# A change to a kernel

A Trainium2 kernel in Tile. Each change is traced through the code before it is run; then its result is given, and at the end why.

## The reference

~~~python
import numpy as np
def setup_inputs():
    return {
        "x": np.random.randn(8192, 8192).astype(np.float32),
        "k": 1,
    }
def reference(x: np.ndarray, k: int) -> np.ndarray:
    return np.rot90(x, k)
import numpy as _np_drawn
_drawn = setup_inputs
def setup_inputs():
    _np_drawn.random.seed(146725708)
    return _drawn()
~~~

## The kernel

This version passes the check below.

~~~python
import copy
import concourse.bass as bass
import concourse.tile as tile
from concourse import mybir
P = 128
R = 1024
T = R // P
W = 4096
G = 4
J = W // (G * P)
CH = G * P
F = G * R
SLOTS = T * J - 1
END = T // 2
H = 2
LAND = 2
OUTS = 3
LINE = 1024
HEAD = 224
def whole_reads(nc):
    for fn in nc.m.functions:
        for block in fn.blocks:
            for n, ins in enumerate(block.instructions):
                if not isinstance(ins, mybir.InstDMACopy):
                    continue
                src = ins.ins[0]
                ap = [list(d) for d in src.ap]
                if len(ap) == 3 and ap[2][0] == 1 and ap[1][0] == ap[2][1]:
                    ap = [ap[0], [1, 1], [1, ap[1][1] * ap[2][1]]]
                    block.instructions[n] = copy.replace(
                        ins,
                        ins=[copy.replace(src, ap=ap)],
                        ant_dge_precooked=False,
                    )
def slot(kk, t, j):
    at = t * J + j if kk % 2 == 0 else J + t + j * T
    return (at + kk // 2 * (J + 1)) % SLOTS
def kernel_body(tc: tile.TileContext, x: bass.AP, k: bass.AP, out: bass.AP):
    nc = tc.nc
    assert k == 1, f"only k=1 supported, got {k}"
    nc.at_finalize(whole_reads)
    N, M = x.shape
    dt = x.dtype
    macros = [(r0, c0) for r0 in range(0, N, R) for c0 in range(0, M, W)]
    KK = len(macros)
    n_out = KK * J
    n_load = KK * T
    assert T == J
    outs = [(kk, range(T), [j]) for kk in range(KK - 1) for j in range(J)]
    wide = T // END
    for t in range(0, T, END):
        for j in range(0, J, wide):
            outs.append((KK - 1, range(t, t + END), range(j, j + wide)))
    assert len(outs) == n_out
    order = [(kk, a, b) for kk in range(KK) for a in range(T) for b in range(J)]
    for i, (kk, t, j) in enumerate(order):
        if i >= SLOTS:
            pk, pj, pt = order[i - SLOTS]
            assert slot(kk, t, j) == slot(pk, pt, pj)
    with tc.tile_critical():
        head = nc.alloc_sbuf_tensor("head", [P, HEAD], dt)
        ident, scratch = head[:, :P], head[:, P : P + 1]
        bufs = [nc.alloc_sbuf_tensor(f"buf{i}", [P, F], dt) for i in range(LAND + OUTS)]
        ring = nc.alloc_sbuf_tensor("ring", [P, SLOTS * CH], dt)
        for b in bufs:
            assert nc.lookup_mloc(b).addr % LINE == 0
        ps = [
            nc.alloc_psum_tensor(f"ps{h}", [P, F // H], mybir.dt.float32)
            for h in range(H)
        ]
        s_id = nc.alloc_semaphore("s_id")
        s_land = [nc.alloc_semaphore(f"s_land{i}") for i in range(LAND + OUTS)]
        s_store = [nc.alloc_semaphore(f"s_store{i}") for i in range(LAND + OUTS)]
        s_rev = nc.alloc_semaphore("s_rev")
        s_first = nc.alloc_semaphore("s_first")
        s_half = nc.alloc_semaphore("s_half")
        s_ev = nc.alloc_semaphore("s_ev")
        def load_buf(m):
            if m < T:
                return m % (LAND + OUTS)
            return LAND + 2 if m == T else (m - T - 1) % LAND
        def out_buf(n):
            e = n - (n_out - J)
            if e < 0:
                return LAND + (n + 1) % OUTS
            ends = [load_buf(n_load - 2)]
            ends += [LAND + (n_out - J + i + 1) % OUTS for i in range(OUTS)]
            ends += [load_buf(n_load - 1)]
            return ends[e % len(ends)]
        pieces, rev = {}, {}
        done = 0
        for m in range(n_load):
            kk, t = divmod(m, T)
            got = []
            if m >= T:
                full = (s_half, H * (m - T + 1))
                first = (s_first, m - T + 2)
            else:
                full = None
                first = (s_first, 1) if t == T - 1 else None
            begin = wide if kk == KK - 1 else 1
            cuts = [0, begin, J - 1, J] if t == T - 1 else [0, J - 1, J]
            if m < T - 1:
                cuts = [0, J]
            for lo, hi in zip(cuts[:-1], cuts[1:]):
                got.append((lo, hi, first if hi == J else full if lo == 0 else None))
                done += 1
                for j in range(lo, hi):
                    rev[m, j] = done
            pieces[m] = got
        def runs(kk, t, lo, hi):
            at = [slot(kk, t, j) for j in range(lo, hi)]
            i = 0
            while i < len(at):
                n = 1
                step = at[i + 1] - at[i] if i + 1 < len(at) else 1
                if step > 0:
                    while i + n < len(at) and at[i + n] - at[i + n - 1] == step:
                        n += 1
                else:
                    step = 1
                yield lo + i, n, at[i], step
                i += n
        def load(e, m):
            r0, c0 = macros[m // T]
            b = load_buf(m)
            e.dma_start(
                out=bufs[b][:], in_=x[r0 + m % T * P : r0 + (m % T + 1) * P, c0 : c0 + W]
            ).then_inc(s_land[b], 16)
        def uses_before(n_or_m, buf):
            return sum(buf(i) == buf(n_or_m) for i in range(n_or_m))
        for m in range(LAND + OUTS):
            load(nc.sync, m)
        with nc.Block() as block:
            @block.gpsimd
            def _(e):
                e.memset(ident, 0.0).then_inc(s_id, 1)
                e.wait_ge(s_id, 1)
                e.affine_select(
                    out=ident,
                    in_=ident,
                    compare_op=mybir.AluOpType.not_equal,
                    fill=1.0,
                    base=0,
                    pattern=[[-1, P]],
                    channel_multiplier=1,
                ).then_inc(s_id, 1)
            @block.sync
            def _(e):
                for m in range(LAND + OUTS, n_load):
                    last = [i for i in range(m) if load_buf(i) == load_buf(m)]
                    e.wait_ge(s_rev, rev[last[-1], J - 1])
                    load(e, m)
                for b in range(LAND + OUTS):
                    n = sum(out_buf(i) == b for i in range(n_out))
                    if n:
                        e.wait_ge(s_store[b], 16 * n)
            @block.vector
            def _(e):
                for m in range(n_load):
                    kk, t = divmod(m, T)
                    b = load_buf(m)
                    a = bufs[b][:].rearrange("p (j c) -> p j c", c=CH)
                    e.wait_ge(s_land[b], 16 * (uses_before(m, load_buf) + 1))
                    for lo, hi, wait in pieces[m]:
                        if wait:
                            e.wait_ge(*wait)
                        for j, n, at, step in runs(kk, t, lo, hi):
                            v = ring[:, at * CH : (at + (n - 1) * step + 1) * CH]
                            i = e.tensor_copy(
                                out=bass.AP(
                                    tensor=v.tensor,
                                    offset=v.offset,
                                    ap=[v.ap[0], [step * CH, n], [1, CH]],
                                ),
                                in_=a[:, j : j + n, ::-1],
                            )
                        i.then_inc(s_rev, 1)
            @block.tensor
            def _(e):
                seen = {}
                def wait(sem, n):
                    if seen.get(sem, 0) < n:
                        seen[sem] = n
                        e.wait_ge(sem, n)
                e.wait_ge(s_id, 2)
                for n, (kk, ts, js) in enumerate(outs):
                    blocks = [(j, g) for j in reversed(js) for g in range(G)]
                    half = len(blocks) // H
                    rows = len(ts) * P
                    def transpose(t, b):
                        j, g = blocks[b]
                        if n:
                            wait(s_ev, H * (n - 1) + b // half + 1)
                        wait(s_rev, rev[kk * T + t, j])
                        at = slot(kk, t, j) * CH + g * P
                        f = b % half * rows + (t - ts[0]) * P
                        i = e.transpose(
                            ps[b // half][:, f : f + P], ring[:, at : at + P], ident
                        )
                        if t == ts[-1] and b % half == half - 1:
                            i.then_inc(s_half, 1)
                        elif t == ts[0] and b == len(blocks) - 1:
                            i.then_inc(s_first, 1)
                    order = [(t, b) for b in range(len(blocks)) for t in ts]
                    if js[0] == 0:
                        order.sort()
                    for t, b in order:
                        transpose(t, b)
            @block.scalar
            def _(e):
                e.wait_ge(s_id, 2)
                e.copy(scratch, ident[:, :1])
                for n, (kk, ts, js) in enumerate(outs):
                    r0, c0 = macros[kk]
                    rows = len(ts) * P
                    b = out_buf(n)
                    for h in range(H):
                        if h == 0:
                            stores = uses_before(n, out_buf)
                            loads = [i for i in range(n_load) if load_buf(i) == b]
                            if stores:
                                e.wait_ge(s_store[b], 16 * stores)
                            elif loads:
                                e.wait_ge(s_rev, rev[loads[-1], J - 1])
                        e.wait_ge(s_half, H * n + h + 1)
                        e.copy(
                            bufs[b][:, h * F // H : (h + 1) * F // H], ps[h][:]
                        ).then_inc(s_ev, 1)
                    top = M - c0 - (js[-1] + 1) * CH
                    e.wait_ge(s_ev, H * (n + 1))
                    e.dma_start(
                        out=out[
                            top : top + len(js) * CH, r0 + ts[0] * P : r0 + ts[0] * P + rows
                        ].rearrange("(g m) f -> m g f", m=P),
                        in_=bufs[b][:].rearrange("m (g f) -> m g f", f=rows),
                    ).then_inc(s_store[b], 16)
_INS = ['x', 'k']
_OUTS = [((8192, 8192), 'float32')]
_NUMBERS = {'k': 1}
def kernel(**inputs):
    import numpy as _np
    import concourse.bacc as _bacc
    import concourse.tile as _tile
    from concourse import mybir as _mybir
    from concourse.bass_utils import run_bass_kernel_spmd as _run
    nc = _bacc.Bacc("TRN2", target_bir_lowering=False, num_devices=1)
    arrays, args = {}, []
    for name in _INS:
        if name in _NUMBERS:
            args.append(_NUMBERS[name])
            continue
        a = _np.ascontiguousarray(inputs[name])
        if a.dtype.kind in "iu":
            a = a.astype(_np.int64)
        arrays[f"in_{name}_dram"] = a
        args.append(nc.dram_tensor(f"in_{name}_dram", a.shape, _mybir.dt.from_np(a.dtype), kind="ExternalInput").ap())
    for i, (shape, dtype) in enumerate(_OUTS):
        dt = _mybir.dt.from_np(_np.dtype(dtype))
        args.append(nc.dram_tensor(f"out_{i}_dram", shape, dt, kind="ExternalOutput").ap())
    with _tile.TileContext(nc) as tc:
        kernel_body(tc, *args)
    r = _run(nc, [arrays], core_ids=[0])
    got = tuple(r.results[0][f"out_{i}_dram"] for i in range(len(_OUTS)))
    return got[0]
~~~

## The check

Each version is built for the chip and then run in the instruction-level simulator with its race detector on. The run must end, and the outputs must be finite and agree with the reference within bounds. A version can fail by a data race, a semaphore race, a deadlock, NaN or inf, wrong values, a read of memory that it has not written, or a refusal by the build. The simulator fills memory that was never written with NaN and refuses most reads of bytes that still belong to an earlier tile. Tile gives a tile its slot at its first write; tiles of one tag take their slots in the order in which the code first writes them, while other ready work may be reordered; a deadlock over slots is found when the kernel is built.

## Change 1, to the kernel above

~~~diff
--- before.py
+++ after.py
@@ -15,8 +15,11 @@
 H = 2
 LAND = 2
 OUTS = 3
-LINE = 1024
-HEAD = 224
+FEW = 28
+SPLIT = 4
+EIGHTH = 32
+LINE = 256
+HEAD = 160
 def whole_reads(nc):
     for fn in nc.m.functions:
         for block in fn.blocks:
@@ -52,6 +55,20 @@
         for j in range(0, J, wide):
             outs.append((KK - 1, range(t, t + END), range(j, j + wide)))
     assert len(outs) == n_out
+    kk, ts, js = outs.pop()
+    ends = [js[-1], js[0]]
+    assert len(js) == 2 and END * P * H * G == F
+    few = [(ends[0], i * 2 * FEW, FEW) for i in range(H * G)]
+    rest = [(ends[0], H * G * 2 * FEW, CH - H * G * 2 * FEW)]
+    outs.append((kk, ts, js, [few[:G], few[G:]]))
+    outs.append((kk, ts, js, [[(ends[1], g * P, P) for g in range(G)], rest]))
+    n_out += 1
+    n_few = n_out - 2
+    def halves(n):
+        if len(outs[n]) == 4:
+            return outs[n][3]
+        blocks = [(j, g * P, P) for j in reversed(outs[n][2]) for g in range(G)]
+        return [blocks[: len(blocks) // H], blocks[len(blocks) // H :]]
     order = [(kk, a, b) for kk in range(KK) for a in range(T) for b in range(J)]
     for i, (kk, t, j) in enumerate(order):
         if i >= SLOTS:
@@ -62,6 +79,7 @@
         ident, scratch = head[:, :P], head[:, P : P + 1]
         bufs = [nc.alloc_sbuf_tensor(f"buf{i}", [P, F], dt) for i in range(LAND + OUTS)]
         ring = nc.alloc_sbuf_tensor("ring", [P, SLOTS * CH], dt)
+        extra = nc.alloc_sbuf_tensor("extra", [P, END * (CH - H * G * 2 * FEW)], dt)
         for b in bufs:
             assert nc.lookup_mloc(b).addr % LINE == 0
         ps = [
@@ -75,16 +93,17 @@
         s_first = nc.alloc_semaphore("s_first")
         s_half = nc.alloc_semaphore("s_half")
         s_ev = nc.alloc_semaphore("s_ev")
+        s_few = nc.alloc_semaphore("s_few")
         def load_buf(m):
             if m < T:
                 return m % (LAND + OUTS)
             return LAND + 2 if m == T else (m - T - 1) % LAND
         def out_buf(n):
-            e = n - (n_out - J)
+            e = n - (KK * J - J)
             if e < 0:
                 return LAND + (n + 1) % OUTS
             ends = [load_buf(n_load - 2)]
-            ends += [LAND + (n_out - J + i + 1) % OUTS for i in range(OUTS)]
+            ends += [LAND + (KK * J - J + i + 1) % OUTS for i in range(OUTS)]
             ends += [load_buf(n_load - 1)]
             return ends[e % len(ends)]
         pieces, rev = {}, {}
@@ -151,8 +170,28 @@
                     last = [i for i in range(m) if load_buf(i) == load_buf(m)]
                     e.wait_ge(s_rev, rev[last[-1], J - 1])
                     load(e, m)
+                kk, ts, js, _ = outs[n_few]
+                b = out_buf(n_few)
+                top = M - macros[kk][1] - (js[-1] + 1) * CH
+                left = macros[kk][0] + ts[0] * P
+                rows = len(ts) * P
+                e.wait_ge(s_ev, H * (n_few + 1))
+                for at in (0, EIGHTH):
+                    for d in range(SPLIT):
+                        first = top + at // EIGHTH * FEW + d
+                        e.dma_start(
+                            out=bass.AP(
+                                tensor=out.tensor,
+                                offset=out[first : first + 1, left : left + 1].offset,
+                                ap=[[SPLIT * M, FEW // SPLIT], [2 * FEW * M, H * G], [1, rows]],
+                            ),
+                            in_=bufs[b][at + d : at + FEW : SPLIT].rearrange(
+                                "m (g f) -> m g f", f=rows
+                            ),
+                        ).then_inc(s_few, 16)
+                e.wait_ge(s_few, 16 * (2 * SPLIT + 1))
                 for b in range(LAND + OUTS):
-                    n = sum(out_buf(i) == b for i in range(n_out))
+                    n = sum(out_buf(i) == b and i != n_few for i in range(n_out))
                     if n:
                         e.wait_ge(s_store[b], 16 * n)
             @block.vector
@@ -165,6 +204,21 @@
                     for lo, hi, wait in pieces[m]:
                         if wait:
                             e.wait_ge(*wait)
+                        if kk == KK - 1 and t >= END and lo == J - 1:
+                            v = ring[:, slot(kk, t, lo) * CH :][:, :CH]
+                            i = e.tensor_copy(
+                                out=v.rearrange("p (g c) -> p g c", c=EIGHTH)[:, :, :FEW],
+                                in_=a[:, lo, CH - H * G * 2 * FEW :].rearrange(
+                                    "p (g c) -> p g c", c=FEW
+                                )[:, ::-1, ::-1],
+                            )
+                            width = CH - H * G * 2 * FEW
+                            i = e.tensor_copy(
+                                out=extra[:, (t - END) * width : (t - END + 1) * width],
+                                in_=a[:, lo, width - 1 :: -1],
+                            )
+                            i.then_inc(s_rev, 1)
+                            continue
                         for j, n, at, step in runs(kk, t, lo, hi):
                             v = ring[:, at * CH : (at + (n - 1) * step + 1) * CH]
                             i = e.tensor_copy(
@@ -184,57 +238,77 @@
                         seen[sem] = n
                         e.wait_ge(sem, n)
                 e.wait_ge(s_id, 2)
-                for n, (kk, ts, js) in enumerate(outs):
-                    blocks = [(j, g) for j in reversed(js) for g in range(G)]
-                    half = len(blocks) // H
+                for n, (kk, ts, js, *_) in enumerate(outs):
+                    parts = halves(n)
                     rows = len(ts) * P
-                    def transpose(t, b):
-                        j, g = blocks[b]
+                    def transpose(t, h, b):
+                        j, off, width = parts[h][b]
                         if n:
-                            wait(s_ev, H * (n - 1) + b // half + 1)
+                            wait(s_ev, H * (n - 1) + h + 1)
                         wait(s_rev, rev[kk * T + t, j])
-                        at = slot(kk, t, j) * CH + g * P
-                        f = b % half * rows + (t - ts[0]) * P
-                        i = e.transpose(
-                            ps[b // half][:, f : f + P], ring[:, at : at + P], ident
-                        )
-                        if t == ts[-1] and b % half == half - 1:
+                        at = slot(kk, t, j) * CH + off
+                        f = b * rows + (t - ts[0]) * P
+                        v = ring[:, at : at + width]
+                        if n == n_few:
+                            width = 2 * EIGHTH
+                            at = slot(kk, t, j) * CH + b * width + h * G * width
+                            v = ring[:, at : at + width]
+                        elif n > n_few and h:
+                            at = (t - ts[0]) * width
+                            v = extra[:, at : at + width]
+                        i = e.transpose(ps[h][:width, f : f + P], v, ident)
+                        if t == ts[-1] and b == len(parts[h]) - 1:
                             i.then_inc(s_half, 1)
-                        elif t == ts[0] and b == len(blocks) - 1:
+                        elif t == ts[0] and h == H - 1 and b == len(parts[h]) - 1:
                             i.then_inc(s_first, 1)
-                    order = [(t, b) for b in range(len(blocks)) for t in ts]
+                    order = [
+                        (t, h, b) for h in range(H) for b in range(len(parts[h])) for t in ts
+                    ]
                     if js[0] == 0:
                         order.sort()
-                    for t, b in order:
-                        transpose(t, b)
+                    for t, h, b in order:
+                        transpose(t, h, b)
             @block.scalar
             def _(e):
                 e.wait_ge(s_id, 2)
                 e.copy(scratch, ident[:, :1])
-                for n, (kk, ts, js) in enumerate(outs):
+                for n, (kk, ts, js, *_) in enumerate(outs):
                     r0, c0 = macros[kk]
+                    parts = halves(n)
                     rows = len(ts) * P
                     b = out_buf(n)
                     for h in range(H):
                         if h == 0:
-                            stores = uses_before(n, out_buf)
+                            before = uses_before(n, out_buf)
                             loads = [i for i in range(n_load) if load_buf(i) == b]
-                            if stores:
-                                e.wait_ge(s_store[b], 16 * stores)
+                            if before:
+                                e.wait_ge(s_store[b], 16 * before)
                             elif loads:
                                 e.wait_ge(s_rev, rev[loads[-1], J - 1])
                         e.wait_ge(s_half, H * n + h + 1)
+                        width = 2 * EIGHTH if n == n_few else parts[h][0][2]
+                        f = len(parts[h]) * rows
                         e.copy(
-                            bufs[b][:, h * F // H : (h + 1) * F // H], ps[h][:]
+                            bufs[b][:width, h * F // H : h * F // H + f], ps[h][:width, :f]
                         ).then_inc(s_ev, 1)
+                    if n == n_few:
+                        continue
                     top = M - c0 - (js[-1] + 1) * CH
+                    col = r0 + ts[0] * P
                     e.wait_ge(s_ev, H * (n + 1))
-                    e.dma_start(
-                        out=out[
-                            top : top + len(js) * CH, r0 + ts[0] * P : r0 + ts[0] * P + rows
-                        ].rearrange("(g m) f -> m g f", m=P),
-                        in_=bufs[b][:].rearrange("m (g f) -> m g f", f=rows),
-                    ).then_inc(s_store[b], 16)
+                    stores = [(top, 0, F // rows, P)]
+                    if n > n_few:
+                        j, off, width = parts[1][0]
+                        stores = [(top + CH, 0, G, P), (top + off, G, 1, width)]
+                    for first, at, g, width in stores:
+                        e.dma_start(
+                            out=out[first : first + g * width, col : col + rows].rearrange(
+                                "(g m) f -> m g f", m=width
+                            ),
+                            in_=bufs[b][:width, at * rows : (at + g) * rows].rearrange(
+                                "m (g f) -> m g f", f=rows
+                            ),
+                        ).then_inc(s_few if g == 1 else s_store[b], 16)
 _INS = ['x', 'k']
 _OUTS = [((8192, 8192), 'float32')]
 _NUMBERS = {'k': 1}
~~~

### Trace

1. The diff in order:
 - Constants: FEW=28, SPLIT=4, EIGHTH=32; LINE 1024 to 256; HEAD 224 to 160.
 - `outs`: the last entry becomes two, with block lists; `n_out`=129, `n_few`=127; `halves` is new.
 - New SBUF tensor `extra`; new semaphore `s_few`; `out_buf` is anchored on `KK * J`.
 - Sync: eight DMAs from the `n_few` buffer, plus new final waits.
 - Vector: a special pair of copies for kk=15, t>=4, j=7, into `ring` and `extra`.
 - Tensor: blocks of variable width, `ps[h][:width]`.
 - Scalar: narrower copies, no store for `n_few`, two stores for n=128.

2. Space. `extra` is 4*(512-448)=256 floats, 1024 bytes. head 640 + bufs 5*16384=81920 + ring 63*2048=129024 + extra 1024 = 212608. The Trainium skill's SBUF page gives 224 KiB less 16 KiB, about 208 KiB, or 212992. The old assertion `addr % LINE == 0` passed with head 896, so the base below head is 128 mod 1024. With base 128 the total is 212736, which leaves 256 bytes. With base 1152 the new total would not fit, while the old one would just fill the space. The printed lines do not fix the base; 128 is the smallest value. New buffer addresses: 128+640=768, a multiple of 256, and 16384 per buffer keeps that. `scratch` ends at column 129 of 160.

3. The lists. KK=16 and the last macro is r0=7168, c0=4096. The popped entry is (15, 4..7, 6..7), so ends=[7,6]. The assertion 4*128*2*4=4096=F holds. few[i]=(7,56i,28), i=0..7; rest=(7,448,64). n=127 has four blocks per half. n=128 has the four blocks of j=6, then `rest`. `halves` for a normal entry gives the former split.

4. Buffers. `out_buf`: e=n-120, ends=[load_buf(126)=1, 3, 4, 2, load_buf(127)=0]. So n=120..128 maps to 1,3,4,2,0,1,3,4,2. n=127 keeps buffer 4 and n=128 takes buffer 2. Does a reuse overtake a store? Scalar waits for `s_store[b], 16 * before`; every earlier use of 4 and of 2 has one increment on it, and n=127 is not an earlier use of buffer 2. Closed.

5. Vector layout. Destination groups are 32 wide with 28 used, 16 groups. Source is columns 64..511 in 16 groups of 28, both dimensions reversed: group g, element c is column 64+28(15-g)+27-c = 511-(28g+c). So ring column 32g+c holds reversed index 28g+c, up to 447. `a[:, lo, width - 1 :: -1]` runs 63 down to 0, reversed indices 448..511, into 64 columns of `extra` at (t-4)*64, at most 256. Does lo==7 always isolate j=7 here? For kk=15 the cuts are [0,7,8], or [0,2,7,8] at t=7. Yes.

6. Does the single `s_rev` increment cover the first copy? It sits on the second copy. The skill's TensorE page gives VectorE as strict FIFO, and the two outputs are disjoint. The runs loop also puts its one increment on the last of several copies. The second copy reads nothing from the first. The count per piece stays one, so `rev` is still exact.

7. Padding. Columns 28..31 of each group are not written by this copy, yet PE reads 64 wide. Were they ever written? Index i=960+8t+7 reuses the slot of i-63, for t=4 order[936], in macro 14, and for t=7 order[960]=(15,0,0). Each earlier occupant was a full 512-column chunk, so finite values lie there. PE's wait on `rev[kk*T+t, 7]` comes after those older writes on the same vector stream. Closed.

8. WAR on those slots. At t=7, m=127, the j=7 piece waits `s_first >= 121`, which is the increment of out n=120. Its order is sorted, and the increment comes at t=0, h=1, b=3, after all t=0 transposes. Out 120 is untouched, so the wait keeps its meaning. `extra` is written once per t and needs no such wait.

9. PE, n=127. h, b give ring columns slot*512+(b+4h)*64, groups 2(b+4h) and the next. Output is `ps[h][:64, b*512+(t-4)*128 : +128]`: one bank per b, four banks. The input [128,64] gives 64 output rows by 128, starting at partition 0. Rows 0..27 are index 56(b+4h)+q, rows 32..59 are 56(b+4h)+28+q. n=128, h=0 reads normal j=6; h=1 reads `extra` into `ps[1][:64, :512]`.

10. PE counts. Each half increments `s_half` at `ts[-1]` on its last block, two per out, also where h=1 has one block. Scalar reads PSUM only after `s_half` 2n+h+1. Across halves the banks are distinct. For normal outs the (t,h,b) order sorts as the old (t,b) did. No conflict.

11. Scalar. n=127 copies [:64] by 2048 twice, filling 4096 columns of buffer 4. n=128 copies 128x2048, then 64x512 at column 2048. Its stores are rows top+512..1023 from columns 0..2047 (g=4) and rows 448..511 from 2048..2559 of 64 partitions (g=1). Both follow `s_ev >= 258`. Normal stores have g=4 or 8, so only that one goes to `s_few`.

12. Sync DMAs. top=0, left=7680, after `s_ev >= 256`, the last copy of n=127. Partition at+d+4i, i=0..6, column group g goes to row 28*(at/32)+d+4i+56g, matching step 9; the maximum is 447. The partition step of 4 is in dim 0. The skill's DMA page warns about later dims stepping partitions; here later dims stay in the row, and 8*512=4096 does not run past it. Whether a stepped dim 0 is refused, the Trainium skill does not say. `whole_reads` rewrites the source to [dim0,[1,1],[1,4096]], the same element count. Rows of the eight DMAs are disjoint.

13. Does `s_few` race? Eight increments come from sync and one from scalar, 9*16=144, and the only wait is `16 * (2 * SPLIT + 1)`=144, which no subset can meet. Final `s_store` counts exclude n=127 and include n=128 once for buffer 2. Both agree.

14. Deadlock? Sync waits for `s_ev` 256 only after all loads are issued; scalar's n=128 needs stores already issued by itself and PE work that does not depend on sync's new DMAs. No cycle.

15. Weighing: index maps, counts and reuse waits all agree. The riskiest new access is the 64-wide PE read across ring padding, closed by the full-width write of the slot's former occupant. What remains is the narrow SBUF margin and the dim 0 partition step, neither shown to fail. The forecast is a pass.

Verdict before the run: it passes the check (chance of passing: 86 in 100).

### Result

The version passed the check. It also gave the right result on a Trainium2 chip.

## Why change 1 passed

A near version was refused by the build:

~~~text
AssertionError: matmul: the stationary operand (lhsT) lowers to [[32256, 128], [28, 2], [1, 32]], which must be a [K, M] pattern with exactly one free dimension (got 3 dims including the partition dim); slice or rearrange lhsT so its free dims merge (the compiler back end: "RHS AP can only have one free dimension")
  line 320, in kernel: kernel_body(tc, *args)
  line 217, in kernel_body: @block.tensor
  line 254, in _: transpose(t, h, b)
  line 243, in transpose: i = e.transpose(ps[h][:width, f : f + P], v, ident)
~~~

From that version to this one (the hunks that bear on the fault; 3 others are left out):

~~~diff
--- before.py
+++ after.py
@@ -80,4 +80,5 @@
         bufs = [nc.alloc_sbuf_tensor(f"buf{i}", [P, F], dt) for i in range(LAND + OUTS)]
         ring = nc.alloc_sbuf_tensor("ring", [P, SLOTS * CH], dt)
+        extra = nc.alloc_sbuf_tensor("extra", [P, END * (CH - H * G * 2 * FEW)], dt)
         for b in bufs:
             assert nc.lookup_mloc(b).addr % LINE == 0
@@ -204,4 +205,19 @@
                         if wait:
                             e.wait_ge(*wait)
+                        if kk == KK - 1 and t >= END and lo == J - 1:
+                            v = ring[:, slot(kk, t, lo) * CH :][:, :CH]
+                            i = e.tensor_copy(
+                                out=v.rearrange("p (g c) -> p g c", c=EIGHTH)[:, :, :FEW],
+                                in_=a[:, lo, CH - H * G * 2 * FEW :].rearrange(
+                                    "p (g c) -> p g c", c=FEW
+                                )[:, ::-1, ::-1],
+                            )
+                            width = CH - H * G * 2 * FEW
+                            i = e.tensor_copy(
+                                out=extra[:, (t - END) * width : (t - END + 1) * width],
+                                in_=a[:, lo, width - 1 :: -1],
+                            )
+                            i.then_inc(s_rev, 1)
+                            continue
                         for j, n, at, step in runs(kk, t, lo, hi):
                             v = ring[:, at * CH : (at + (n - 1) * step + 1) * CH]
@@ -235,10 +251,10 @@
                         v = ring[:, at : at + width]
                         if n == n_few:
-                            v = bass.AP(
-                                tensor=v.tensor,
-                                offset=v.offset,
-                                ap=[v.ap[0], [FEW, 2], [1, EIGHTH]],
-                            )
                             width = 2 * EIGHTH
+                            at = slot(kk, t, j) * CH + b * width + h * G * width
+                            v = ring[:, at : at + width]
+                        elif n > n_few and h:
+                            at = (t - ts[0]) * width
+                            v = extra[:, at : at + width]
                         i = e.transpose(ps[h][:width, f : f + P], v, ident)
                         if t == ts[-1] and b == len(parts[h]) - 1:
~~~

The easiest place to break was the operand of `i = e.transpose(ps[h][:width, f : f + P], v, ident)` for `n == n_few`. Each transpose must put two 28-column groups on output partitions 0..27 and 32..59, so each group must take up 32 columns of the operand as it is read.

The near version built that spacing in the read, with `ap=[v.ap[0], [FEW, 2], [1, EIGHTH]]` over an unpadded chunk. That is two overlapping runs at step 28. The message prints exactly this as `[[32256, 128], [28, 2], [1, 32]]`, where 32256 is 63*512, one `ring` row. It refuses the pattern because lhsT may have only one free dimension. The rule comes from the message.

This version moves the gap into VectorE's write, `out=v.rearrange("p (g c) -> p g c", c=EIGHTH)[:, :, :FEW]`. PE then reads `v = ring[:, at : at + width]`, 64 adjacent columns that form one free dimension. Sixteen padded groups fill all 512 columns, so the remaining 64 values go to `extra` and are read there contiguously. Padding columns 28..31 of each group still hold finite values from the slot's former full-width chunk, and they land on output rows that no store reads.

The trace in hindsight. The forecast was right. Steps 5, 7 and 9 decided it: layout, finite padding, and 64 adjacent columns per transpose. Step 9 recorded that contiguous read but never tested it against the one-free-dimension rule, the rule the near version broke; step 15 ranked the padding read first instead. Step 2 rested on an unprinted allocation base; the build settles that the space fits. Step 12 left the partition step of 4 open; the build, simulator and chip runs settle it for this DMA. Step 6 closed the first copy's completion by FIFO order: the Trainium skill warns that a dependent VectorE read without a wait can be stale, but here PE waits on the later copy's increment.

To carry over. When a change pads or regroups columns for a TensorE transpose, check that the data operand lowers to exactly one free dimension. If the gap is written by an earlier copy instead, check that the gap columns already hold finite data.
